# A change to a kernel

A Trainium2 kernel in raw Bass. Each change is traced through the code before it is run; then its result is given, and at the end why.

## The inputs

From the reference program:

~~~python
D_MODEL = 1024
BATCH = 1
SEQ = 1024
DEPTH = 1
DEC_BATCH = 8
DEC_SEQ = 4
PAST_LEN = 256
PAGE_SIZE = 128
N_HEADS = 8
HEAD_DIM = 64
ATT_DIM = N_HEADS * HEAD_DIM
IDX_HEADS = 8
IDX_DIM = 64
TOPK_MAX = 256
D_CONV = D_MODEL // 2
CONV_W = 31
D_FF = ((8 * D_MODEL // 3 + 255) // 256) * 256
ROPE_THETA = 10000.0
Q_BLOCK = 128
EPS = 1e-6
N_MOD = 9
NEG = -1e30
N_IN = 2 * D_CONV + 3 * ATT_DIM + IDX_HEADS * IDX_DIM + IDX_DIM + IDX_HEADS + 2 * D_MODEL
kernel_name = 'macaron_conv_dsa_hybrid_step'
_drawn_inputs = setup_inputs
def setup_inputs(seed: int = 0) -> dict:
    key = jax.random.key(seed)
    ks = iter(jax.random.split(key, 40))
    nrm = lambda shape, scale: jax.random.normal(next(ks), shape, jnp.float32) * scale
    n_pages = PAST_LEN // PAGE_SIZE
    n_pool = (DEC_BATCH * n_pages * 5) // 4
    perm = jax.random.permutation(next(ks), n_pool)[: DEC_BATCH * n_pages]
    page_table = perm.reshape(DEC_BATCH, n_pages).astype(jnp.int32)
    gain = lambda shape: 1.0 + nrm(shape, 0.1)
    return {
        'x_prompt': nrm((BATCH, SEQ, D_MODEL), 1.0),
        'x_sample': nrm((DEC_BATCH, DEC_SEQ, D_MODEL), 1.0),
        'cache_k': nrm((DEPTH, n_pool, PAGE_SIZE, N_HEADS, HEAD_DIM), 1.0),
        'cache_v': nrm((DEPTH, n_pool, PAGE_SIZE, N_HEADS, HEAD_DIM), 1.0),
        'cache_idx_k': nrm((DEPTH, n_pool, PAGE_SIZE, IDX_DIM), 1.0),
        'state_conv': nrm((DEPTH, DEC_BATCH, CONV_W - 1, D_CONV), 0.5),
        'page_table': page_table,
        'c_prompt': nrm((BATCH, D_MODEL), 1.0),
        'c_sample': nrm((DEC_BATCH, D_MODEL), 1.0),
        'w_ada': nrm((DEPTH, D_MODEL, N_MOD * D_MODEL), D_MODEL ** -0.5),
        'b_ada': nrm((DEPTH, N_MOD * D_MODEL), 0.01),
        'g_ffn1': gain((DEPTH, D_MODEL)),
        'w1_gate': nrm((DEPTH, D_MODEL, D_FF), D_MODEL ** -0.5),
        'w1_up': nrm((DEPTH, D_MODEL, D_FF), D_MODEL ** -0.5),
        'w1_down': nrm((DEPTH, D_FF, D_MODEL), D_FF ** -0.5),
        'g_mix': gain((DEPTH, D_MODEL)),
        'w_in': nrm((DEPTH, D_MODEL, N_IN), D_MODEL ** -0.5),
        'w_dw': nrm((DEPTH, CONV_W, D_CONV), CONV_W ** -0.5),
        'b_dw': nrm((DEPTH, D_CONV), 0.01),
        'ln_g': gain((DEPTH, D_CONV)),
        'ln_b': nrm((DEPTH, D_CONV), 0.01),
        'w_conv_out': nrm((DEPTH, D_CONV, D_MODEL), D_CONV ** -0.5),
        'w_attn_o': nrm((DEPTH, ATT_DIM, D_MODEL), ATT_DIM ** -0.5),
        'w_out': nrm((DEPTH, D_MODEL, D_MODEL), D_MODEL ** -0.5),
        'g_ffn2': gain((DEPTH, D_MODEL)),
        'w2_gate': nrm((DEPTH, D_MODEL, D_FF), D_MODEL ** -0.5),
        'w2_up': nrm((DEPTH, D_MODEL, D_FF), D_MODEL ** -0.5),
        'w2_down': nrm((DEPTH, D_FF, D_MODEL), D_FF ** -0.5),
        'g_final': gain((D_MODEL,)),
    }
def setup_inputs(seed=0):
    import zlib
    import numpy as np
    out = dict(_drawn_inputs(seed))
    spreads = {}
    factors = {'b_ada': 4.044, 'b_dw': 8.0, 'ln_b': 30.84}
    for name, (base, spread) in spreads.items():
        noise = np.random.default_rng([zlib.crc32(name.encode()), seed]).standard_normal(out[name].shape)
        drawn = base * np.exp(spread * noise) if base else spread * noise
        out[name] = __import__('jax').numpy.asarray(drawn.astype(out[name].dtype))
    for name, factor in factors.items():
        out[name] = (out[name] * factor).astype(out[name].dtype)
    return out
~~~

## The kernel

This version passes the check below. Parts that the changes do not touch are left out, as marked.

~~~python
from contextlib import ExitStack
import numpy as np
import concourse.bass as bass
from concourse import mybir
ALU = mybir.AluOpType
ACT = mybir.ActivationFunctionType
AX_X = mybir.AxisListType.X
F32 = mybir.dt.float32
F32R = mybir.dt.float32r
U32 = mybir.dt.uint32
I32 = mybir.dt.int32
P = 128
D = 1024
KD = D // P
SEQ = 1024
# ... lines 16 to 18 left out
TOK = SEQ + NSAMP
# ... lines 20 to 26 left out
H = 8
HD = 64
ATT = H * HD
D_CONV = 512
CW = 31
HIST = CW - 1
# ... lines 33 to 48 left out
T_Z = T_FFN1 + 6 * NPAIR
NZ = 41
T_MIX = T_Z + NZ
# ... lines 52 to 59 left out
ROW_BADA, ROW_G1, ROW_GM, ROW_G2, ROW_GF, ROW_LNG, ROW_LNB, ROW_BDW = 0, 72, 80, 88, 96, 104, 108, 112
NROWS = 116
C_ID, C_CAUSAL, C_SEL, C_SELT, C_EPS, C_HEAD = 0, 128, 256, 320, 576, 578
# ... lines 63 to 88 left out
def build(nc, a, out, consts, rope):
    no_layer = ("x_prompt", "x_sample", "page_table", "c_prompt", "c_sample", "g_final")
    L0 = {n: t[0] for n, t in a.items() if n not in no_layer}
    with ExitStack() as ctx:
        def sem(name):
            return ctx.enter_context(nc.semaphore(name))
        at = [16640]
        def place(name, shape, dt, offset=None):
            size = 4
            for s in shape[1:]:
                size *= s
            if offset is None:
                offset = at[0]
                at[0] += (size + 31) // 32 * 32
            assert offset + size <= 229368, (name, offset + size)
            return nc.alloc_sbuf_tensor_at(name, list(shape), dt, offset=offset)
        cst = place("cst", [P, NCONST], F32)
        ident = cst[:, C_ID:C_ID + P]
        eps = cst[:, C_EPS:C_EPS + 1]
        ones = place("ones", [P, P], F32)
        par = place("par", [P, NROWS], F32)
        taps = place("taps", [P, 4, CW], F32)
# ... lines 111 to 116 stand in the diff
        HB = at[0]
        assert HB + (3 * KD + 4) * TOK * 4 + 11264 + 32768 <= 229368
        NB = HB + KD * TOK * 4
        RB = NB + 2 * KD * TOK * 4
        h = place("h", [P, KD, TOK], F32, HB)
        nhi = place("nhi", [P, KD, TOK], F32R, NB)
        nlo = place("nlo", [P, KD, TOK], F32R, NB + KD * TOK * 4)
# ... lines 124 to 134 left out
        assert at[0] == HB
        at[0] = RB + 16896 + 4224 + 11264 + 32768
# ... lines 137 to 143 left out
        main = ctx.enter_context(nc.psum_tensor("main", [P, NBANK, 512], F32))
        aux = ctx.enter_context(nc.psum_tensor("aux", [P, 2, 512], F32))
        raw_ready = [sem(f"raw_ready{s}") for s in range(RING)]
        hi_done = sem("hi_done")
        split_done = sem("split_done")
# ... lines 149 to 172 left out
        ln_sem = {k: sem(f"ln_{k}") for k in ("sq", "mm", "sd", "rs", "ml", "af", "hi", "lo")}
# ... lines 174 to 180 left out
        def load_tile(sp, T, slot, loads):
            sp.wait_ge(split_done, T - RING + 1)
            for dst, src in loads(raw[:, slot]):
                sp.dma_start(dst, src).then_inc(raw_ready[slot], 16)
        def cols(w, c0, n=P):
            return lambda slot: [(slot.rearrange("p (k m) -> p k m", k=KD)[:, :, 0:n],
                                  w.rearrange("(k p) m -> p k m", p=P)[:, :, c0:c0 + n])]
        def split(pool, T, slot, turn, used):
# ... lines 189 to 193 left out
            pool.tensor_tensor(wlo[:, slot], raw[:, slot], whi[:, slot].bitcast(F32), ALU.subtract)\
                .then_inc(split_done, 1)
        def product(pe, bank, slot, chunks, hi, lo, m0, m=P, mstride=P, c0=0):
# ... lines 197 to 219 left out
        def ada_load(sp, g, slot, turn):
            sp.wait_ge(ada_mm, g + 1)
            sp.dma_start(ada_raw[:, slot], L0["w_ada"].rearrange("(k p) m -> p k m", p=P)
                         [:, :, bass.ts(g, 4 * P)]).then_inc(ada_in[slot], 16)
        NINIT = 1 + 1 + 1 + 18
        def pe_init(pe):
            pe.wait_ge(consts_in, 16)
            pe.wait_ge(rows_in, 11 * 16)
            pe.transpose(main[:, 0, 0:NROWS], prow[:, :], ident[0:NROWS, 0:NROWS]).then_inc(init_t, 1)
# ... lines 229 to 251 left out
        def dve_init(dve):
            dve.memset(ones[:, :], 1.0).then_inc(ones_set, 1)
            dve.wait_ge(init_t, 1)
            dve.tensor_copy(par[:, :], main[:, 0, 0:NROWS]).then_inc(init_e, 1)
            dve.wait_ge(init_t, 2)
            dve.tensor_copy(taps[:, :, :], main[:, 1, 0:4 * CW].rearrange("p (c k) -> p c k", c=4)).then_inc(init_e, 1)
# ... lines 258 to 325 left out
        def norm(q, i, after_act=None, after_dve=None, after_pe=None, beside=None):
# ... lines 327 to 348 left out
            def act(act):
# ... lines 350 to 354 left out
                for t in range(NTC):
# ... lines 356 to 363 left out
                    for half in range(2):
                        g = 2 * t + half
                        norm_wait(act, q, "ml", g + 1)
                        for c in range(4 * half, 4 * half + 4):
                            if i is None:
                                last = act.activation(tmp[:, c, :], tmp[:, c, :], ACT.Copy,
                                                      scale=par[:, ROW_GF + c:ROW_GF + c + 1])
                            else:
                                last = act.activation(tmp[:, c, 0:n], tmp[:, c, 0:n], ACT.Identity,
                                                      scale=a_of[:, c, 0:1], bias=b_of[:, c, 0:1])
# ... lines 374 to 432 left out
        def ffn(q, T0, A0, wg, wu, wd, i, nrm, with_ada):
# ... lines 434 to 459 left out
            def pe_up(pe, j, k, t):
                base = 3 * (k % 2)
                pe.wait_ge(split_done, T0 + 6 * j + k + 1)
# ... lines 463 to 469 left out
            def pe_step(pe, j, first):
# ... lines 471 to 480 left out
                for half in range(2):
# ... lines 482 to 485 left out
                    pe.wait_ge(split_done, T0 + 6 * j + 4 + half + 1)
# ... lines 487 to 514 left out
            def act(act):
                norm_wait(act, q, "lo", 6)
# ... lines 517 to 527 left out
            def dve(dve):
                with dve.Fori(0, NPAIR) as j:
# ... lines 530 to 539 left out
                    for d in range(24):
# ... lines 541 to 547 left out
                        if t == 2:
                            dve.tensor_tensor(small[:, c, :].rearrange("p (b s) -> p b s", b=NSEQ),
                                              main[:, d % NBANK, PLAST:TC].rearrange("p (b s) -> p b s", b=NSEQ),
                                              gate[:, c, 1:NCOND].unsqueeze(2).to_broadcast([P, NSEQ, SNEW]),
                                              ALU.mult).then_inc(f["samp"], 1)
# ... lines 553 to 563 left out
        conv_y = place("conv_y", [P, 4, TOK], F32, HB)
# ... lines 565 to 567 left out
        UB = RB + 36 * P * 4
        uext = place("uext", [P, 4, HIST + SEQ], F32, UB)
# ... lines 570 to 603 left out
        glu = sem("glu")
# ... lines 605 to 621 left out
        wprep = sem("wprep")
        idx_mm = sem("idx_mm")
        idx_act = sem("idx_act")
        idx_set = sem("idx_set")
# ... lines 626 to 631 stand in the diff
        PIECES = [(b, hh, c0, min(512, P * (b + 1) - c0)) for b in range(2, 8) for hh in range(H)
                  for c0 in range(0, P * (b + 1), 512)]
        PIECE0 = {b: [i for i, x in enumerate(PIECES) if x[0] == b][0] for b in range(2, 8)}
        def pieces(b, hh):
            return [(n, c0, w) for n, (bb, h_, c0, w) in enumerate(PIECES) if (bb, h_) == (b, hh)]
# ... lines 637 to 642 left out
        for b in range(3, 8):
            for hh in range(H):
                AFTER.setdefault(first + hh * BESIDE[b] // H, []).extend(pieces(b, hh))
# ... lines 646 to 648 left out
        assert first == 3 * (Z_LOOP - Z_Q)
        def m1_sp(sp):
# ... lines 651 to 662 left out
            for b in range(NSEQ):
                for pg in range(2):
                    page = sp.value_load(a["page_table"][b:b + 1, pg:pg + 1], min_val=0,
                                         max_val=L0["cache_idx_k"].shape[0] - 1)
                    sp.dma_start(ipage[:, 2 * b + pg, :].rearrange("p (t d) -> p t d", t=2),
                                 L0["cache_idx_k"][bass.ds(page, 1), :, :].rearrange("o p d -> (o p) d")
                                 .unsqueeze(1).to_broadcast([P, 2, HD])).then_inc(page_in, 16)
            norm_wait(sp, "m", "lo", 6)
# ... lines 671 to 676 left out
        def m1_pool(pool):
            def post(L):
                s = L % 2
                if Z_Q <= L < Z_V:
# ... lines 681 to 683 left out
                    pool.tensor_tensor(zsw[:, s, :], zsw[:, s, :], rot[:, 1, :], ALU.mult).then_inc(rope_b, 1)
                    pool.tensor_tensor(zraw[:, s, :], zraw[:, s, :], rot[:, 0, :], ALU.mult).then_inc(rope_b, 1)
                    pool.wait_ge(rope_b, 3 * n + 2)
                    pool.tensor_tensor(zraw[:, s, :], zraw[:, s, :], zsw[:, s, :], ALU.add).then_inc(rope_b, 1)
                elif Z_GLU <= L < Z_GATE and (L - Z_GLU) % 2:
                    c = (L - Z_GLU) // 2
                    pool.wait_ge(z_free, 6 + 3 * L + 3)
                    if c == 0:
                        pool.wait_ge(si_sel, 2)
                        pool.memset(uext[:, :, 0:HIST], 0.0).then_inc(uzero, 1)
                    pool.tensor_tensor(uext[:, c, HIST:], zraw[:, 1, 0:SEQ], zraw[:, 0, 0:SEQ], ALU.mult)\
                        .then_inc(glu, 1)
# ... lines 696 to 698 left out
                    pool.tensor_tensor(unew[:, c, :], zraw[:, 1, SEQ:TOK], zraw[:, 0, SEQ:TOK], ALU.mult)\
                        .then_inc(glu, 1)
                    pool.tensor_tensor(uext_s[:, c, :, HIST:],
                                       zraw[:, 1, SEQ:TOK].rearrange("p (b s) -> p b s", b=NSEQ),
                                       zraw[:, 0, SEQ:TOK].rearrange("p (b s) -> p b s", b=NSEQ), ALU.mult)\
                        .then_inc(glu, 1)
# ... lines 705 to 721 left out
        def z_product(pe, L, T, slot, V, parity, m=P, then=None, ts=range(NTC)):
            pe.wait_ge(split_done, T + 1)
# ... lines 724 to 729 left out
        def m1_pe(pe):
# ... lines 731 to 776 left out
            def score(n):
                b, hh, c0, w = PIECES[n]
                if n >= 2:
                    pe.wait_ge(idx_act, n - 1)
                lo = HD * (hh % 2)
# ... lines 782 to 810 left out
        def m1_act(act):
            act.wait_ge(h_out, 16)
            for L in range(Z_Q):
# ... lines 814 to 824 left out
                if L == 0:
                    act.wait_ge(wprep, 3)
                    act.dma_start(w_d.rearrange("b h s -> h b s"),
                                  kiw[64:72, SEQ:TOK].rearrange("h (b s) -> h b s", b=NSEQ)).then_inc(w_out_d, 16)
# ... lines 829 to 843 left out
            act.dma_start(out[4][0, 0].rearrange("(t p) d -> p t d", p=P), kw_tok[:, 0:8, 0:HD]).then_inc(ki_out, 16)
            act.dma_start(out[8][0].rearrange("b s d -> (b s) d"), kw_tok[0:NSAMP, 8, 0:HD]).then_inc(ki_out, 16)
            for b in range(NSEQ):
# ... lines 847 to 850 left out
                if b % 4 == 3:
# ... lines 852 to 854 left out
                    act.activation(rs[:, b // 4, :], main[:, b // 4 + 1, 0:SKEYS], ACT.Relu,
                                   scale=wra[:, b // 4:b // 4 + 1]).then_inc(si_r, 1)
            act.wait_ge(wprep, 3 + 3)
            def weigh(n):
                b, hh, c0, w = PIECES[n]
# ... lines 860 to 886 left out
            for c in range(4):
                L = Z_GLU + 2 * c
                if c:
                    act.wait_ge(glu, 3 * c)
                evac(act, zraw[:, 1, :], L, 0, ACT.Copy, then=weigh)
                evac(act, zraw[:, 0, :], L + 1, 0, ACT.Sigmoid, then=weigh)
            act.wait_ge(glu, 12)
# ... lines 894 to 905 left out
        def m1_dve(dve):
            norm_wait(dve, "m", "lo", 6)
            dve.memset(qib[:, :, :, :], 0.0).then_inc(si_prep, 1)
            dve.wait_ge(rope_tab, 32)
            for L in range(Z_Q):
# ... lines 911 to 913 left out
                dve.tensor_tensor(zsw[0:n, s, :], zsw[0:n, s, :], rot[0:n, 1, :], ALU.mult).then_inc(rope_a, 1)
                dve.wait_ge(z_free, 6 + 3 * L + 3)
                dve.tensor_tensor(dst, zraw[0:n, s, :], rot[0:n, 0, :], ALU.mult).then_inc(rope_a, 1)
                dve.wait_ge(rope_a, 3 * L + 2)
                dve.tensor_tensor(dst, dst, zsw[0:n, s, :], ALU.add).then_inc(rope_a, 1)
                if L == 3:
                    dve.wait_ge(kib_in, 16)
                    for i in range(2):
                        dve.tensor_copy(kis[0:HD, i, PAST:SKEYS], kiw[0:HD, SEQ:TOK]).then_inc(si_prep, 1)
                        dve.tensor_copy(kis[HD:P, i, PAST:SKEYS], ki_b[HD:P, SEQ:TOK]).then_inc(si_prep, 1)
                if L:
# ... lines 925 to 927 left out
                    for p in range(2):
                        r, hh = slice(HD * p, HD * p + HD), 2 * c + p
                        dve.tensor_copy(qib[r, c, :, SNEW * hh:SNEW * (hh + 1)],
                                        qi[r, c, SEQ:TOK].rearrange("p (b s) -> p b s", b=NSEQ)).then_inc(si_prep, 1)
            scale = float(np.float32((H * HD) ** -0.5))
            dve.wait_ge(wr_in, 16)
            dve.scalar_tensor_tensor(wra[:, :], wr[:, :], -1.0, wr[:, :], ALU.mult, ALU.max).then_inc(si_prep, 1)
            dve.tensor_scalar(wrs[:, :], wr[:, :], 0.0, 2.0 * scale, ALU.is_ge, ALU.mult).then_inc(si_prep, 1)
            dve.wait_ge(si_prep, 15)
            dve.tensor_scalar(wrs[:, :], wrs[:, :], scale, None, ALU.subtract).then_inc(si_prep, 1)
# ... lines 938 to 941 left out
            dve.tensor_scalar(wsgn[:, :, :], kw_tok[:, 0:8, HD:72], 0.0, 2.0 * scale, ALU.is_ge, ALU.mult).then_inc(wprep, 1)
            dve.wait_ge(wprep, 5)
            dve.tensor_scalar(wsgn[:, :, :], wsgn[:, :, :], scale, None, ALU.subtract).then_inc(wprep, 1)
# ... lines 945 to 975 left out
            for b in range(2, 8):
# ... lines 977 to 989 left out
                dve.tensor_scalar(scores, scores, IS_TAKEN, NEG, ALU.is_gt, ALU.mult).then_inc(tk, 1)
# ... lines 991 to 1001 left out
            dve.tensor_scalar(one_s[:, :], ki_b[0:NSAMP, SKEYS:2 * SKEYS], atf[:, 0:1], -NEG,
                              ALU.is_equal, ALU.mult).then_inc(tk, 1)
            dve.tensor_scalar(pick_s[:, :], pick_s[:, :], IS_TAKEN, NEG, ALU.is_gt, ALU.mult).then_inc(tk, 1)
            dve.wait_ge(tk, base + 5)
            dve.tensor_tensor(pick_s[:, :], pick_s[:, :], one_s[:, :], ALU.add).then_inc(tk, 1)
            dve.wait_ge(uzero, 1)
            dve.wait_ge(st_e, 2)
            dve.wait_ge(glu, 12)
            for c in range(4):
                ys_ = conv_y[:, c, SEQ:TOK]
                if c:
                    dve.wait_ge(cv, 6 * c - 1)
                for new in range(SNEW):
                    dve.tensor_tensor(conv_p[:, :, new, :], uext_s[:, c, :, new:new + CW],
                                      taps[:, c, :].unsqueeze(1).to_broadcast([P, NSEQ, CW]), ALU.mult)\
                        .then_inc(cv, 1)
                dve.wait_ge(cv, 6 * c + 4)
                dve.tensor_reduce(ys_, conv_p[:, :, :, :].rearrange("p b s k -> p (b s) k"), AX_X, ALU.add)\
                    .then_inc(cv, 1)
                dve.wait_ge(cv, 6 * c + 5)
                dve.tensor_scalar(ys_, ys_, par[:, ROW_BDW + c:ROW_BDW + c + 1], None, ALU.add).then_inc(cv, 1)
            conv_chunk(dve, 0)
        CV_DEC = 4 * 6
        CV_HALF = CV_DEC + 2 * CW
        def conv_chunk(dve, c, k0=0, k1=CW):
            if k0 == 0:
                conv_first(dve, c)
            with dve.Fori(max(k0, 1), k1) as k:
                dve.wait_ge(cv, CV_DEC + CW * c + k)
                conv_tap(dve, c, taps[:, c, bass.ds(k, 1)], bass.ds(k, SEQ))
        def conv_first(dve, c):
            dve.tensor_scalar(conv_y[:, c, 0:SEQ], uext[:, c, 0:SEQ], taps[:, c, 0:1],
                              par[:, ROW_BDW + c:ROW_BDW + c + 1], ALU.mult, ALU.add).then_inc(cv, 1)
        def conv_tap(dve, c, tap, at):
            y = conv_y[:, c, 0:SEQ]
            dve.scalar_tensor_tensor(y, uext[:, c, at], tap, y, ALU.mult, ALU.add).then_inc(cv, 1)
        qa = place("qa", [P, 4, TOK], F32, NB)
# ... lines 1039 to 1045 stand in the diff
        vraw = place("vraw", [P, 4, TOK], F32, HB + 16896)
        kpg = place("kpg", [P, 4, 2, ATT], F32, UB + 16896)
        vpg = [place(f"vpg{b}", [P, 2, ATT], F32, (HB if b < 4 else UB) + 16896 + 4096 * (b % 4)) for b in range(NSEQ)]
        conv_hi = place("conv_hi", [P, 4, TOK], F32R, UB)
# ... lines 1050 to 1056 stand in the diff
        qb = place("qb", [P, 4, NSEQ, 32], F32, NB + 61440)
# ... lines 1058 to 1065 stand in the diff
        gates = place("gates", [P, 2, 2, TOK], F32, RB)
        q_in, k_in, v_in = sem("q_in"), sem("k_in"), sem("v_in")
        kv_t, kv_e = sem("kv_t"), sem("kv_e")
        kst_out = [sem("kst_out0"), sem("kst_out1")]
        u_t, u_e, u_out = sem("u_t"), sem("u_e"), sem("u_out")
# ... lines 1071 to 1079 left out
        qk_mm, at_l, at_nb, at_e = sem("qk_mm"), sem("at_l"), sem("at_nb"), sem("at_e")
        pt_t, pt_e, pv_mm = sem("pt_t"), sem("pt_e"), sem("pv_mm")
        at_r, at_o, ot_mm, o_c = sem("at_r"), sem("at_o"), sem("ot_mm"), sem("o_c")
        at_m, o_h, o_l = sem("at_m"), sem("o_h"), sem("o_l")
        g_in = [sem("g_in0"), sem("g_in1")]
        mix_free, mix_a, mix_hi, mix_lo = sem("mix_free"), sem("mix_a"), sem("mix_hi"), sem("mix_lo")
        h_in = [sem("h_in0"), sem("h_in1")]
        out_free, out_s = sem("out_free"), sem("out_s")
# ... lines 1088 to 1101 stand in the diff
        def mix_load(m):
            def loads(slot):
                v = slot.rearrange("p (k m) -> p k m", k=KD)
                return [(v[:, 4 * i:4 * i + 4, :], w.rearrange("(k p) m -> p k m", p=P)[:, :, bass.ts(m, P)])
                        for i, w in enumerate((L0["w_conv_out"], L0["w_attn_o"]))]
            return loads
        def m2_sp(sp):
            for m in range(3):
                load_tile(sp, T_MIX + m, (T_MIX + m) % RING, mix_load(m))
# ... lines 1111 to 1121 left out
            sp.wait_ge(cv, CV_DEC)
# ... lines 1123 to 1128 left out
            sp.dma_start(ka[:, :, :], k_d).then_inc(k_in, 16)
            sp.dma_start(qa[:, :, :], q_d).then_inc(q_in, 16)
# ... lines 1131 to 1140 left out
            for m in range(3, KD):
                gate_load(sp, m - 3)
                load_tile(sp, T_MIX + m, (T_MIX + m) % RING, mix_load(m))
# ... lines 1144 to 1151 left out
        def gate_load(sp, m):
            if m < 2:
                sp.wait_ge(pt_t, len(PARTS))
            else:
                sp.wait_ge(mix_free, 3 + 3 * (m - 1))
            for i in range(2):
                sp.dma_start(gates[:, m % 2, i, :], gate_d[:, KD * i + m, :]).then_inc(g_in[m % 2], 16)
        def turn(T):
            return T // RING + len([x for x in range(T_MIX, T_MIX + KD) if x <= T and x % RING == T % RING])
# ... lines 1161 to 1166 stand in the diff
                T = T_OUT + m
                used = ACC_MIX + 6 * (KD - 3 + m) + 6 if m < 3 else ACC_OUT + 3 * (m - 3) + 3
                split(pool, T, T % RING, turn(T), used)
        def m2_pe(pe):
            pe.wait_ge(z_free, 6 + 3 * NZ)
            def turn_pages(b):
                pe.wait_ge(kp_in[b % 4], 32 * (b // 4 + 1))
                for pg in range(2):
                    if 2 * b + pg >= 2:
                        pe.wait_ge(kp_e, 2 * b + pg - 1)
                    for c in range(4):
                        last = pe.transpose(main[:, pg, bass.ts(c, P)], kpg[:, b % 4, pg, bass.ts(c, P)], ident)
# ... lines 1179 to 1183 left out
            for g in range(18):
                if g == 9:
                    pe.wait_ge(k_in, 16)
                t, src = g % 9, (vraw, ka)[g // 9]
# ... lines 1188 to 1193 left out
            pe.wait_ge(glu, 12)
# ... lines 1195 to 1197 left out
            last.then_inc(u_t, 1)
            for c in range(4):
                last = pe.transpose(main[0:NSAMP, 1, bass.ts(c, P)], unew[:, c, :], ident)
            last.then_inc(u_t, 1)
# ... lines 1202 to 1216 left out
            for half in range(2):
# ... lines 1218 to 1220 left out
                for k in range(3):
                    n = P if k < 2 else NSAMP
                    last = pe.transpose(main[0:n, 2, bass.ts(k, P)], ls[:, half, k * P:k * P + n], ident)
                last.then_inc(sp_t, 1)
            pe.wait_ge(sp_e, 4)
            for b in range(NSEQ):
                if b % 4 == 0:
                    pe.wait_ge(vp_in[b // 4], 32 * 4)
                rows = bass.ts(b % 4, 32)
# ... lines 1230 to 1234 left out
            for c in range(4):
                for half in range(2):
                    last = pe.matmul(main[:, 1, NSAMP * c:NSAMP * (c + 1)], osel[:, half, bass.ts(c, P)],
                                     cst[:, C_SEL + 32 * half:C_SEL + 32 * half + 32], start=(half == 0),
# ... lines 1239 to 1254 stand in the diff
                for i, (m, part) in enumerate(PARTS):
                    if m != n:
                        continue
# ... lines 1258 to 1278 stand in the diff
                for c in range(4):
# ... lines 1280 to 1294 stand in the diff
                for c in range(4):
                    last = pe.matmul(main[:, t, 0:TC], ones[:, :], conv_y[:, c, tcs(t)], start=(c == 0), stop=(c == 3))
                last.then_inc(ln_s, 1)
            for t in range(NTC):
                pe.wait_ge(ln_sem["sq"], t + 1)
                for c in range(4):
                    last = pe.matmul(main[:, 3 + t, 0:TC], ones[:, :], sqc[:, c, :], start=(c == 0), stop=(c == 3))
# ... lines 1302 to 1304 left out
            def mix_tile(T, slot, free):
                pe.wait_ge(split_done, T + 1)
                for i, (xh, xl) in ((1, (o_hi, o_lo)), (0, (conv_hi, conv_lo))):
                    for t in range(NTC):
                        if i == 1:
                            pe.wait_ge(mix_free, free + t + 1)
                        else:
                            pe.wait_ge(ln_sem["lo"], t + 1)
                        product(pe, main[:, (ACC_MIX + 2 * t + i) % NBANK, 0:TC], slot, range(4),
                                lambda c: xh[:, c, tcs(t)], lambda c: xl[:, c, tcs(t)], 0, c0=4 * i)\
# ... lines 1315 to 1321 left out
            def out_tile(T, k, m):
                back = (1, 3, 2)[k]
                pe.wait_ge(split_done, T + 1)
# ... lines 1325 to 1333 left out
        def m2_act(act):
# ... lines 1335 to 1364 left out
            for i, n in enumerate((HIST, NSAMP)):
                act.wait_ge(u_t, i + 1)
# ... lines 1367 to 1374 left out
            for half in range(2):
                act.wait_ge(ss, 8 * half + 2)
                act.activation(ls[:, half, :], main[:, 4 + half, 0:SKEYS], ACT.Exp, bias=nb[:, half:half + 1],
                               scale=HD ** -0.5, accum_out=sums[:, 0, half:half + 1]).then_inc(se, 1)
# ... lines 1379 to 1385 left out
            act.activation(o_hi[:, :, SEQ:TOK], main[:, 1, 0:4 * NSAMP].rearrange("p (c n) -> p c n", c=4), ACT.Copy)\
                .then_inc(so_e, 1)
            act.wait_ge(kst_out[0], 16 * 5)
            act.wait_ge(kst_out[1], 16 * 4)
            def turned(n):
# ... lines 1391 to 1407 stand in the diff
                    b, hh = n // H, n % H
# ... lines 1409 to 1418 stand in the diff
                        .then_inc(o_h, 1)
            for t in range(NTC):
                act.wait_ge(ln_y, t + 1)
                if t:
                    act.wait_ge(ln_sem["mm"], t)
                act.activation(sqc[:, :, :], conv_y[:, :, tcs(t)], ACT.Square).then_inc(ln_sem["sq"], 1)
                act.wait_ge(ln_sem["mm"], t + 1)
                act.activation(rstd_c[:, tcs(t)], main[:, 3 + t, 0:TC], ACT.Sqrt, scale=1.0 / D_CONV, bias=eps)\
                    .then_inc(ln_sem["sd"], 1)
            for t in range(NTC):
                act.wait_ge(ln_sem["ml"], t + 1)
                for c in range(4):
                    last = act.activation(conv_y[:, c, tcs(t)], conv_y[:, c, tcs(t)], ACT.Silu,
                                          scale=par[:, ROW_LNG + c:ROW_LNG + c + 1],
                                          bias=par[:, ROW_LNB + c:ROW_LNB + c + 1])
                last.then_inc(ln_sem["af"], 1)
                act.wait_ge(ln_sem["af"], t + 1)
                act.activation(conv_hi[:, :, tcs(t)], conv_y[:, :, tcs(t)], ACT.Copy).then_inc(ln_sem["hi"], 1)
# ... lines 1437 to 1442 left out
        def m2_dve(dve):
# ... lines 1444 to 1447 left out
            for c in range(4):
                for s in range(2):
                    dve.tensor_copy(kts[:, s, c, PAST:SKEYS], ka[:, c, SEQ:TOK]).then_inc(sa_q, 1)
                for p in range(2):
                    r, hh = slice(HD * p, HD * p + HD), 2 * c + p
                    dve.tensor_copy(qb[r, c, :, SNEW * hh:SNEW * (hh + 1)],
                                    qa[r, c, SEQ:TOK].rearrange("p (b s) -> p b s", b=NSEQ)).then_inc(sa_q, 1)
            conv_chunk(dve, 1, 0, 18)
            for half in range(2):
                dve.wait_ge(sl_mm, 4 * half + 4)
                dve.reduce_max(mx[:, half:half + 1], main[:, 4 + half, 0:SKEYS], AX_X).then_inc(ss, 1)
                dve.wait_ge(ss, 8 * half + 1)
                dve.tensor_scalar(nb[:, half:half + 1], mx[:, half:half + 1], -HD ** -0.5, None, ALU.mult)\
# ... lines 1461 to 1464 left out
                dve.tensor_scalar(ls[:, half, :], ls[:, half, :], rinv[:, 0, half:half + 1], None, ALU.mult)\
# ... lines 1466 to 1469 left out
            for half in range(2):
                dve.wait_ge(so_mm, 4 * half + 4)
                dve.tensor_tensor(osel[:, half, :].rearrange("p (h d) -> p h d", h=H),
                                  main[:, (3, 0)[half], :].rearrange("p (h d) -> p h d", h=H),
                                  cst[:, C_HEAD:C_HEAD + H].unsqueeze(2).to_broadcast([P, H, HD]), ALU.mult)\
                    .then_inc(so_s, 1)
# ... lines 1476 to 1504 stand in the diff
                    dve.wait_ge(at_r, b + 1)
                    if b:
# ... lines 1507 to 1522 stand in the diff
                dve.scalar_tensor_tensor(y, main[:, t, 0:TC].unsqueeze(1).to_broadcast([P, 4, TC]), -1.0 / D_CONV, y,
                                         ALU.mult, ALU.add).then_inc(ln_y, 1)
            for t in range(NTC):
                dve.wait_ge(ln_sem["sd"], t + 1)
                dve.reciprocal(rstd_c[:, tcs(t)], rstd_c[:, tcs(t)]).then_inc(ln_sem["rs"], 1)
                dve.wait_ge(ln_sem["rs"], t + 1)
                y = conv_y[:, :, tcs(t)]
                dve.tensor_tensor(y, y, rstd_c[:, tcs(t)].unsqueeze(1).to_broadcast([P, 4, TC]), ALU.mult)\
                    .then_inc(ln_sem["ml"], 1)
            dve.drain().then_inc(mix_free, 3)
            for t in range(NTC):
                dve.wait_ge(ln_sem["hi"], t + 1)
                dve.tensor_tensor(conv_lo[:, :, tcs(t)], conv_y[:, :, tcs(t)], conv_hi[:, :, tcs(t)].bitcast(F32),
                                  ALU.subtract).then_inc(ln_sem["lo"], 1)
            dve.wait_ge(o_l, 8)
            dve.drain().then_inc(mix_lo, 2)
            with dve.Fori(0, KD // 2) as i:
                for k in range(2):
                    dve.wait_ge(g_in[k], 32 * i + 32)
                    for t in range(NTC):
                        s = (3 * k + t) % 2
                        x, y = mixt[:, s, 0, :], mixt[:, s, 1, :]
                        at = 18 * i + 9 * k + 3 * t
# ... lines 1546 to 1549 left out
                        dve.tensor_tensor(y, main[:, (ACC_MIX + 2 * t + 1) % NBANK, 0:TC], gates[:, k, 1, tcs(t)],
                                          ALU.mult).then_inc(mix_free, 1)
                        dve.wait_ge(mix_free, 3 + 6 * i + 3 * k + t + 1)
                        dve.wait_ge(mix_a, at + 1)
                        dve.tensor_tensor(x, x, y, ALU.add).then_inc(mix_a, 2)
# ... lines 1555 to 1560 left out
            def out_tile(k, m, at):
                for t in range(NTC):
                    n = TC if t < 2 else PLAST
                    bank = main[:, 3 * (k % 2) + t, :]
                    dve.wait_ge(acc_done, ACC_OUT + at + t + 1)
# ... lines 1566 to 1575 left out
                    dve.scalar_tensor_tensor(hm[:, t * TC:t * TC + n], bank[:, 0:n], gm[:, 0:1],
                                             hm[:, t * TC:t * TC + n], ALU.mult, ALU.add).then_inc(out_free, 1)
# ... lines 1578 to 1658 left out
        def _(pool):
            pool.drain().then_inc(split_done, RING)
# ... lines 1661 to 1748 left out
~~~

## The check

Each version is built for the chip and then run in the instruction-level simulator with its race detector on. The run must end, and the outputs must be finite and agree with the reference within bounds. A version can fail by a data race, a semaphore race, a deadlock, NaN or inf, wrong values, a read of memory that it has not written, or a refusal by the build. The simulator fills memory that was never written with NaN and refuses most reads of bytes that still belong to an earlier tile.

## Change 1, to the kernel above

~~~diff
--- before.py
+++ after.py
@@ -111,6 +111,7 @@
         ada = place("ada", [P, ADA_TILES, NCOND], F32)
         mod_a = place("mod_a", [P, 3, KD, NCOND], F32)
         ccol = place("ccol", [P, KD, NCOND], F32)
+        RAW0 = at[0]
         raw = place("raw", [P, RING, 8 * P], F32)
         whi = place("whi", [P, RING, 8 * P], F32R)
         wlo = place("wlo", [P, RING, 8 * P], F32R)
@@ -626,6 +627,7 @@
         idx_sum = sem("idx_sum")
         tk = sem("tk")
         cv = sem("cv")
+        cv_prod, cv_sum = sem("cv_prod"), sem("cv_sum")
         uzero = sem("uzero")
         def off(b):
             return P * (b * (b + 1) // 2)
@@ -1039,7 +1041,7 @@
         ka = place("ka", [P, 4, TOK], F32, NB + 16896)
         vtok = place("vtok", [P, 8, ATT], F32, NB + 33792)
         vnew = place("vnew", [NSAMP, ATT], F32, NB + 50176)
-        lb = place("lb", [P, 2, SEQ], F32, NB + 52224)
+        lbs = [place("lb", [P, 2, SEQ], F32, NB + 50176), place("lb_raw", [P, 2, SEQ], F32, RAW0)]
         kts = place("kts", [P, 2, 4, SKEYS], F32, NB + 52224)
         sqc = place("sqc", [P, 4, TC], F32, NB + 52224)
         rstd_c = place("rstd_c", [P, TOK], F32, NB + 60416)
@@ -1050,7 +1052,7 @@
         conv_lo = place("conv_lo", [P, 4, TOK], F32R, HB)
         o_hi = place("o_hi", [P, 4, TOK], F32R, HB + 16896)
         o_lo = place("o_lo", [P, 4, TOK], F32R, UB + 16896)
-        pt = place("pt", [P, 2, 8, P], F32, UB + 33792)
+        pts4 = [place("pt", [P, 2, 8, P], F32, UB + 33792), place("pt_n", [P, 2, 8, P], F32, NB + 58368)]
         kst = place("kst", [P, 2, ATT], F32, UB + 33792)
         ust = place("ust", [NSAMP, 2, D_CONV], F32, UB + 37888)
         osel = place("osel", [P, 2, ATT], F32, UB + 33792)
@@ -1058,8 +1060,8 @@
         pts = place("pts", [P, 2, 3, P], F32, UB + 37888)
         otok = place("otok", [P, ATT], F32, UB + 41984)
         ls = place("ls", [P, 2, SKEYS], F32, UB + 41984)
-        mx = place("mx", [P, 2], F32, UB + 44320)
-        nb = place("nb", [P, 2], F32, UB + 44352)
+        mx = place("mx", [P, 4], F32, UB + 44320)
+        nb = place("nb", [P, 4], F32, UB + 44352)
         sums = place("sums", [P, 2, H], F32, UB + 44384)
         rinv = place("rinv", [P, 2, H], F32, UB + 44448)
         mixt = place("mixt", [P, 2, 2, TC], F32, UB + 33792)
@@ -1088,14 +1090,18 @@
         NQ = 8 * H
         PARTS = [(n, p) for n in range(NQ) for p in range(1 + (n // H >= 4))]
         LAST_PART = {n: max(i for i, x in enumerate(PARTS) if x[0] == n) + 1 for n in range(NQ)}
-        per_pair = [0, 0, 0, 1, 1, 2, 2, 2]
-        TAPS_AT, made = [], 0
-        for n in range(NQ):
-            TAPS_AT.append(range(made, min(made + per_pair[n // H], 2 * CW)))
-            made = TAPS_AT[-1].stop
-        assert made == 2 * CW
-        TAPS_AT += [[]] * 7
-        CV_TOTAL = CV_DEC + 4 * CW
+        POOL_TAPS = 20
+        DVE_TAPS = [(2, k) for k in range(CW)] + [(3, k) for k in range(POOL_TAPS, CW)]
+        TAPS_AT = [[] for n in range(NQ + 10)]
+        for i in range(len(DVE_TAPS)):
+            TAPS_AT[1 + 3 * i // 2].append(i)
+        conv_acc = place("conv_acc", [P, SEQ], F32, UB)
+        conv_tmp = place("conv_tmp", [P, SEQ], F32, UB + 4 * SEQ)
+        CV_TOTAL = CV_HALF + len(DVE_TAPS) + 1
+        def lb_of(n):
+            return lbs[n % 4 // 2][:, n % 2]
+        def pt_of(n):
+            return pts4[n % 4 // 2][:, n % 2]
         TK_SAMPLE = 1 + 6 * (2 * (TOPK // 8) + 1) + 2 * (TOPK_S // 8) + 6
         ZDONE = ACC_Z + 3 * NZ
         cond_gate = ada[:, 5 * KD:6 * KD, :]
@@ -1161,6 +1167,17 @@
         def m2_pool(pool):
             for m in range(KD):
                 T = T_MIX + m
+                if m == 3:
+                    pool.wait_ge(u_t, 2)
+                    pool.wait_ge(cv, CV_HALF)
+                    pool.tensor_scalar(conv_acc[:, :], uext[:, 3, 0:SEQ], taps[:, 3, 0:1], par[:, ROW_BDW + 3:ROW_BDW + 4],
+                                       ALU.mult, ALU.add).then_inc(cv_sum, 1)
+                    for k in range(1, POOL_TAPS):
+                        pool.wait_ge(cv_sum, k)
+                        pool.tensor_scalar(conv_tmp[:, :], uext[:, 3, k:k + SEQ], taps[:, 3, k:k + 1], None, ALU.mult)\
+                            .then_inc(cv_prod, 1)
+                        pool.wait_ge(cv_prod, k)
+                        pool.tensor_tensor(conv_acc[:, :], conv_acc[:, :], conv_tmp[:, :], ALU.add).then_inc(cv_sum, 1)
                 used = ACC_Z + 3 * (NZ - 3 + m) + 3 if m < 3 else ACC_MIX + 6 * (m - 3) + 6
                 split(pool, T, T % RING, turn(T), used)
             for m in range(KD):
@@ -1239,16 +1256,18 @@
                                      stop=(half == 1))
             last.then_inc(so_t, 1)
             pe.wait_ge(so_e, 2)
-            def logits(n):
-                b, hh = n // H, n % H
-                lo = HD * (hh % 2)
-                if n >= 2:
-                    pe.wait_ge(at_l, n - 1)
+            def logits(u):
+                b, hp = u // (H // 2), u % (H // 2)
+                if u:
+                    pe.wait_ge(at_l, 2 * u)
                 for c0 in range(0, P * (b + 1), 512):
                     w = min(512, P * (b + 1) - c0)
-                    last = pe.matmul(main[:, 2 * (n % 2) + c0 // 512, 0:w], qa[lo:lo + HD, hh // 2, bass.ts(b, P)],
-                                     ka[lo:lo + HD, hh // 2, c0:c0 + w], start=True, stop=True)
-                last.then_inc(qk_mm, 1)
+                    for s in range(2):
+                        r = slice(HD * s, HD * s + HD)
+                        last = pe.matmul(main[:, 2 * s + c0 // 512, 0:w], qa[r, hp, bass.ts(b, P)],
+                                         ka[r, hp, c0:c0 + w], start=True, stop=True)
+                        if c0 + w == P * (b + 1):
+                            last.then_inc(qk_mm, 1)
             def turn_weights(n):
                 b = n // H
                 pe.wait_ge(at_e, n + 1)
@@ -1258,21 +1277,23 @@
                     before = [j for j in range(i) if PARTS[j][1] == part]
                     if before:
                         pe.wait_ge(pt_e, before[-1] + 1)
-                    if part == 0 and n % H == 3 and n > H:
+                    if part == 0 and n % H == 4 and n > H:
                         pe.wait_ge(o_c, n // H)
                     for k in range(4 * part, min(4 * part + 4, b + 1)):
-                        last = pe.transpose(main[:, 4 + part, bass.ts(k % 4, P)], lb[:, n % 2, bass.ts(k, P)], ident)
+                        last = pe.transpose(main[:, 4 + part, bass.ts(k % 4, P)], lb_of(n)[:, bass.ts(k, P)], ident)
                     last.then_inc(pt_t, 1)
-            def values(n):
-                b, hh = n // H, n % H
-                pe.wait_ge(pt_e, LAST_PART[n])
-                if hh == 0 and b >= 2:
+            def values(u):
+                b, hp = u // (H // 2), u % (H // 2)
+                pe.wait_ge(pt_e, LAST_PART[2 * u + 1])
+                if hp == 0 and b >= 2:
                     pe.wait_ge(at_m, b - 1)
-                o = aux[HD * (hh % 2):HD * (hh % 2) + HD, b % 2, bass.ts(hh // 2, P)]
                 for k in range(b + 1):
-                    last = pe.matmul(o, vtok[:, k, bass.ts(hh, HD)], pt[:, n % 2, k, :],
-                                     start=(k == 0), stop=(k == b))
-                last.then_inc(pv_mm, 1)
+                    for s in range(2):
+                        last = pe.matmul(aux[HD * s:HD * s + HD, b % 2, bass.ts(hp, P)],
+                                         vtok[:, k, bass.ts(2 * hp + s, HD)], pt_of(2 * u + s)[:, k, :],
+                                         start=(k == 0), stop=(k == b))
+                        if k == b:
+                            last.then_inc(pv_mm, 1)
             def turn_sums(b, n):
                 pe.wait_ge(at_o, b + 1)
                 pe.wait_ge(pt_e, LAST_PART[n])
@@ -1280,15 +1301,17 @@
                     last = pe.transpose(main[:, 4, bass.ts(c, P)], otok[:, bass.ts(c, P)], ident)
                 last.then_inc(ot_mm, 1)
             logits(0)
-            for n in range(NQ + 3):
-                if n + 1 < NQ:
-                    logits(n + 1)
-                if 1 <= n <= NQ:
-                    values(n - 1)
-                if n < NQ:
-                    turn_weights(n)
-                if n % H == 2 and n > H:
-                    turn_sums(n // H - 1, min(n, NQ - 1))
+            for u in range(NQ // 2 + 2):
+                if u + 1 < NQ // 2:
+                    logits(u + 1)
+                if u < NQ // 2:
+                    turn_weights(2 * u)
+                if 1 <= u <= NQ // 2:
+                    values(u - 1)
+                if u < NQ // 2:
+                    turn_weights(2 * u + 1)
+                if u % 4 == 1 and u > 4:
+                    turn_sums(u // 4 - 1, min(2 * u + 1, NQ - 1))
             for t in range(NTC):
                 if t == 0:
                     pe.wait_ge(cv, CV_TOTAL)
@@ -1391,17 +1414,17 @@
                 for i, (m, part) in enumerate(PARTS):
                     if m != n:
                         continue
-                    if part == 0 and n >= 2:
-                        act.wait_ge(pv_mm, n - 1)
+                    if part == 0 and n >= 4:
+                        act.wait_ge(pv_mm, n - 3)
                     act.wait_ge(pt_t, i + 1)
                     k0, k1 = 4 * part, min(4 * part + 4, n // H + 1)
-                    act.activation(pt[:, n % 2, k0:k1, :],
+                    act.activation(pt_of(n)[:, k0:k1, :],
                                    main[:, 4 + part, 0:P * (k1 - k0)].rearrange("p (k n) -> p k n", n=P), ACT.Copy)\
                         .then_inc(pt_e, 1)
-            for n in range(NQ + 6):
-                if 1 <= n <= NQ:
-                    turned(n - 1)
-                if n % H == 3 and n > H:
+            for n in range(NQ + 8):
+                if 2 <= n < NQ + 2:
+                    turned(n - 2)
+                if n % H == 5 and n > H:
                     act.wait_ge(ot_mm, n // H)
                     act.activation(otok[:, :], main[:, 4, :], ACT.Copy).then_inc(o_c, 1)
                 if n < NQ:
@@ -1409,10 +1432,10 @@
                     act.wait_ge(at_nb, n + 1)
                     if hh == 0 and b >= 2:
                         act.wait_ge(at_r, b - 1)
-                    act.activation(lb[:, n % 2, 0:P * (b + 1)], lb[:, n % 2, 0:P * (b + 1)], ACT.Exp,
-                                   bias=nb[:, n % 2:n % 2 + 1], scale=HD ** -0.5,
+                    act.activation(lb_of(n)[:, 0:P * (b + 1)], lb_of(n)[:, 0:P * (b + 1)], ACT.Exp,
+                                   bias=nb[:, n % 4:n % 4 + 1], scale=HD ** -0.5,
                                    accum_out=sums[:, b % 2, hh:hh + 1]).then_inc(at_e, 1)
-                if n % H == 5 and n > H:
+                if n % H == 7 and n > H:
                     b = n // H - 1
                     act.wait_ge(at_m, b + 1)
                     act.activation(o_hi[:, :, bass.ts(b, P)], otok[:, :].rearrange("p (c n) -> p c n", c=4), ACT.Copy)\
@@ -1476,29 +1499,33 @@
             dve.wait_ge(so_e, 1)
             dve.tensor_tensor(o_lo[:, :, SEQ:TOK], main[:, 1, 0:4 * NSAMP].rearrange("p (c n) -> p c n", c=4),
                               o_hi[:, :, SEQ:TOK].bitcast(F32), ALU.subtract).then_inc(so_e, 1)
-            for n in range(NQ + 7):
+            dve.wait_ge(split_done, T_MIX + 3)
+            for n in range(NQ + 10):
                 if n < NQ:
                     b = n // H
                     w = P * (b + 1)
                     dve.wait_ge(qk_mm, n + 1)
-                    if n >= 2:
-                        dve.wait_ge(pt_t, LAST_PART[n - 2])
-                        dve.wait_ge(at_nb, n - 1)
-                    dve.tensor_tensor_reduce(lb[:, n % 2, 0:w],
+                    if n >= 4:
+                        dve.wait_ge(pt_t, LAST_PART[n - 4])
+                        dve.wait_ge(at_nb, n - 3)
+                    dve.tensor_tensor_reduce(lb_of(n)[:, 0:w],
                                              main[:, 2 * (n % 2):2 * (n % 2) + 2, :].rearrange("p a n -> p (a n)")[:, 0:w],
                                              pick[:, off(b):off(b + 1)], 1.0, 3 * NEG, ALU.add, ALU.max,
-                                             mx[:, n % 2:n % 2 + 1]).then_inc(at_l, 1)
+                                             mx[:, n % 4:n % 4 + 1]).then_inc(at_l, 1)
                     dve.wait_ge(at_l, n + 1)
-                    dve.tensor_scalar(nb[:, n % 2:n % 2 + 1], mx[:, n % 2:n % 2 + 1], -HD ** -0.5, None, ALU.mult)\
+                    dve.tensor_scalar(nb[:, n % 4:n % 4 + 1], mx[:, n % 4:n % 4 + 1], -HD ** -0.5, None, ALU.mult)\
                         .then_inc(at_nb, 1)
-                for j in TAPS_AT[n]:
-                    c, k = 2 + j % 2, j // 2
+                for i in TAPS_AT[n]:
+                    c, k = DVE_TAPS[i]
+                    dve.wait_ge(cv, CV_HALF + i)
                     if k == 0:
-                        conv_first(dve, c)
+                        conv_first(dve, 2)
+                    elif (c, k) == (3, POOL_TAPS):
+                        dve.tensor_scalar(conv_y[:, 3, 0:SEQ], uext[:, 3, k:k + SEQ], taps[:, 3, k:k + 1], None,
+                                          ALU.mult).then_inc(cv, 1)
                     else:
-                        dve.wait_ge(cv, CV_HALF + j - 1)
                         conv_tap(dve, c, taps[:, c, k:k + 1], slice(k, k + SEQ))
-                if n % H == 1 and n > H:
+                if n % H == 2 and n > H:
                     b = n // H - 1
                     dve.wait_ge(at_e, H * (b + 1))
                     dve.reciprocal(rinv[:, b % 2, :], sums[:, b % 2, :]).then_inc(at_r, 1)
@@ -1507,16 +1534,19 @@
                         dve.wait_ge(o_l, b)
                     dve.tensor_copy(otok[:, :].rearrange("p (h d) -> p h d", h=H),
                                     rinv[:, b % 2, :].unsqueeze(2).to_broadcast([P, H, HD])).then_inc(at_o, 1)
-                if n % H == 4 and n > H:
+                if n % H == 6 and n > H:
                     b = n // H - 1
                     dve.wait_ge(o_c, b + 1)
                     dve.wait_ge(pv_mm, H * (b + 1))
                     dve.tensor_tensor(otok[:, :], aux[:, b % 2, :], otok[:, :], ALU.mult).then_inc(at_m, 1)
-                if n % H == 6 and n > H:
-                    b = n // H - 1
+                if n % H == 0 and n > H:
+                    b = n // H - 2
                     dve.wait_ge(o_h, b + 1)
                     dve.tensor_tensor(o_lo[:, :, bass.ts(b, P)], otok[:, :].rearrange("p (c n) -> p c n", c=4),
                                       o_hi[:, :, bass.ts(b, P)].bitcast(F32), ALU.subtract).then_inc(o_l, 1)
+            dve.wait_ge(cv_sum, POOL_TAPS)
+            dve.wait_ge(cv, CV_TOTAL - 1)
+            dve.tensor_tensor(conv_y[:, 3, 0:SEQ], conv_y[:, 3, 0:SEQ], conv_acc[:, :], ALU.add).then_inc(cv, 1)
             for t in range(NTC):
                 dve.wait_ge(ln_s, t + 1)
                 y = conv_y[:, :, tcs(t)]
~~~

### Trace

1. Hunks in order.
 - `RAW0 = at[0]` names the base of `raw`.
 - New semaphores `cv_prod` and `cv_sum`.
 - `lb` becomes `lbs`: one pair at NB+50176 (was 52224), one over `raw`.
 - `pt` becomes `pts4`; the second pair sits at NB+58368.
 - `mx` and `nb` grow to 4 columns.
 - Tap tables: 20 taps of chunk 3 go to Pool, with `conv_acc` and `conv_tmp` at UB; `CV_TOTAL` is new.
 - `m2_pool` gains the tap loop at m == 3.
 - PE: `logits` and `values` work per head pair; `o_c` wait at n%H==4; new loop order.
 - Act: `turned` lags by 2; slots are n%4; block steps at 5 and 7.
 - DVE: a `split_done` wait; slots n%4; new taps; block steps at 2, 6 and 0; a final add.

2. Sizes. TOK = 1056, so HB to NB is 33792 bytes, and the NB region holds 67584. `lbs[0]` covers NB+50176..58368, `pt_n` NB+58368..66560, inside the region. `ls[:, half, k*P:k*P+n]` with n = 32 at k = 2 gives SKEYS = 288. So `kts` covers 52224..61440 and `qb` 61440..65536. `mx` ends at UB+44336, before `nb` at 44352; `nb` ends at 44368, before `sums` at 44384.

3. Does `lb_raw` collide with weight tiles? It takes 8192 bytes of `raw`. The `used` formula (tile m takes over from z tile NZ-3+m) makes RING 3, so `raw` is 12288 bytes. The startup `drain().then_inc(split_done, RING)` makes split T leave the count at T+1, consistent with `pe.wait_ge(split_done, T + 1)`. DVE waits `T_MIX + 3`, so mix tiles 0, 1 and 2 have been read. The next load into `raw` is that of T_MIX+3, which SP issues after `gate_load(sp, 0)` with `sp.wait_ge(pt_t, len(PARTS))`. That count is the last transpose reading `lb`, and closes the other side.

4. Does `lbs[0]` or `pt_n` overwrite live sample data? `kts` and `qb` feed the `sl_mm` products, which DVE waits for at `4 * half + 4`; the `so_mm` waits follow before the loop. `pt_n` is written by Act after a `pt_t` from PE, issued after those products; the skill page on TensorE says matmuls complete in program order. Later, `sqc` and `rstd_c` reuse these bytes after `ln_y` and `ln_sem["mm"]`, which PE reaches only after the last `values`.

5. `vnew` at NB+50176..52224 is newly covered, on partitions 0 to 31, by head 0 and head 4 of each group of four. PE reads of it belong to the sample value products, and `so_mm` 8 orders them. An output DMA out of `vnew` would need a completion wait that covers it. `kst_out` counts 5 and 4 are just the nine K tiles. The lines which store V are left out, and so is any wait on them. No printed line shows such a DMA. This stays an unresolved risk, not a finding.

6. Pool taps. `conv_acc` (UB..+4096) and `conv_tmp` (+4096..+8192) lie over `uext` chunk 0 (0..4216) and chunk 1 (4216..8432). Chunk 2 starts at 8432, chunk 3 at 12648, so neither is touched. Convolution reads of chunks 0 and 1 end at cv = CV_HALF = 24+62 = 86; the state transposes end at `u_t` 2. Pool waits for both. Inside: the first sum makes `cv_sum` 1; k = 1 waits 1, product makes `cv_prod` 1, add makes `cv_sum` 2; k = 19 ends at 20. Every product waits for the add that read `conv_tmp` before. The two pointer scalars are both F32 in SBUF, and no operand is in PSUM.

7. DVE taps. There are 31+11 = 42. Tap 0 lands at n = 1, tap 31 at 1+46 = 47, tap 41 at 1+61 = 62; the list has 74 entries. Tap i waits 86+i and adds one, so the 42nd leaves 128. `CV_TOTAL` = 86+42+1 = 129; the final add waits 128 and `cv_sum` 20, then makes 129, which PE awaits. Tap 31 is `(3, POOL_TAPS)`, a plain multiply initialising `conv_y` chunk 3; taps 20 to 30 and Pool's 0 to 19 with the bias cover each tap once. `conv_hi`, which overlays `conv_acc`, comes after `ln_s`, hence after that add.

8. `logits(u)`: s = 0 uses rows 0 to 63 and banks 0 and 1, s = 1 rows 64 to 127 and banks 2 and 3, so the two row tiles never share a bank. `at_l` 2u means that DVE has read both previous heads. `qk_mm` gets its two increments at the last chunk, s = 0 first; completion is in order.

9. `values(u)` interleaves two accumulation groups in one `aux` bank. Outputs are partitions 0..63 and 64..127, different quadrants. The skill page on PSUM says that `first_mm` clears bits only in the quadrants written and that groups in different quadrants are independent. Contraction is over all 128 rows for both. So the partial sums survive.

10. Slots. DVE at n = 4 waits `pt_t` LAST_PART[0], so head 0's `lb` is read and, through `at_e`, `nb[0]` too. Act at head 4 waits `pv_mm` 1, head 0's last use of its `pt` slot. Both recur with period 4.

11. Is there a cycle? PE at u = 6: `logits(7)` needs `at_l` 14, DVE n = 13, which needs only `logits(6)` from u = 5. `turn_weights(12)` needs `o_c` 1: Act n = 13 gives it after `ot_mm` 1, from `turn_sums(0, 11)` at u = 5. That needs `at_o` 1 (DVE n = 10) and `turned(11)`, which Act runs at n = 13 before waiting `ot_mm`. Then `values(5)` needs `turned(11)`, done; `turn_weights(13)` needs `turned(12)`, Act n = 14, which waits `pv_mm` 9, head 8, from `values(4)` at u = 5. No loop.

12. Block steps for b = 0: `at_r` and `at_o` at DVE 10, `o_c` at Act 13, `at_m` at DVE 14, `o_h` at Act 15, `o_l` at DVE 16. Block 1 rewrites `otok` at DVE 18 after `o_l` 1. Ends: DVE 66, 70 and 72 give b = 7 within range 74; Act 69 and 71 within 72; PE u = 33 gives `turn_sums(7, 63)` within 34. `values(31)` runs at u = 32. `aux` bank reuse waits `at_m` b-1 (b = 2: DVE 14, before PE u = 9 needs it).

13. Weighing. Every printed count, slot and bank closes. The riskiest new access is the `lb` write over `raw`, closed by `dve.wait_ge(split_done, T_MIX + 3)` and by the `pt_t` wait in `gate_load`. What remains is `vnew`: should a store of it be in flight with no wait that DVE follows, the detector would report a data race. Printed lines show no such store, so a pass is forecast, with that reserve.

Verdict before the run: it passes the check (chance of passing: 63 in 100).

### Result

The version passed the check. It also gave the right result on a Trainium2 chip.

## Why change 1 passed

A near version was refused by the build:

~~~text
ValueError: I-1763: Engine Pool is invalid for TensorScalarPtr instruction. Must be DVE. A scalar_tensor_tensor runs only on the Vector engine (DVE), and the compiler refuses the program. Use nc.vector.scalar_tensor_tensor
  line 1763, in kernel: build(nc, {n: ins[f"in_{n}"] for n in _INS}, outs, ins["in_consts"], ins["in_rope"])
  line 1675, in build: @block.gpsimd
  line 1680, in _: m2_pool(pool)
  line 1172, in m2_pool: pool.scalar_tensor_tensor(y, uext[:, 3, k:k + SEQ], taps[:, 3, k:k + 1], y,
~~~

From that version to this one (the hunks that bear on the fault; one other is left out):

~~~diff
--- before.py
+++ after.py
@@ -628,5 +628,5 @@
         tk = sem("tk")
         cv = sem("cv")
-        cv_pool = sem("cv_pool")
+        cv_prod, cv_sum = sem("cv_prod"), sem("cv_sum")
         uzero = sem("uzero")
         def off(b):
@@ -1091,6 +1091,12 @@
         PARTS = [(n, p) for n in range(NQ) for p in range(1 + (n // H >= 4))]
         LAST_PART = {n: max(i for i, x in enumerate(PARTS) if x[0] == n) + 1 for n in range(NQ)}
-        TAPS_AT = [[n // 2] if n % 2 and n // 2 < CW else [] for n in range(NQ)] + [[]] * 10
-        CV_TOTAL = CV_DEC + 3 * CW
+        POOL_TAPS = 20
+        DVE_TAPS = [(2, k) for k in range(CW)] + [(3, k) for k in range(POOL_TAPS, CW)]
+        TAPS_AT = [[] for n in range(NQ + 10)]
+        for i in range(len(DVE_TAPS)):
+            TAPS_AT[1 + 3 * i // 2].append(i)
+        conv_acc = place("conv_acc", [P, SEQ], F32, UB)
+        conv_tmp = place("conv_tmp", [P, SEQ], F32, UB + 4 * SEQ)
+        CV_TOTAL = CV_HALF + len(DVE_TAPS) + 1
         def lb_of(n):
             return lbs[n % 4 // 2][:, n % 2]
@@ -1163,13 +1169,14 @@
                 T = T_MIX + m
                 if m == 3:
-                    pool.wait_ge(glu, 12)
-                    pool.wait_ge(cv, CV_DEC)
-                    y = conv_y[:, 3, 0:SEQ]
-                    pool.tensor_scalar(y, uext[:, 3, 0:SEQ], taps[:, 3, 0:1], par[:, ROW_BDW + 3:ROW_BDW + 4],
-                                       ALU.mult, ALU.add).then_inc(cv_pool, 1)
-                    for k in range(1, CW):
-                        pool.wait_ge(cv_pool, k)
-                        pool.scalar_tensor_tensor(y, uext[:, 3, k:k + SEQ], taps[:, 3, k:k + 1], y,
-                                                  ALU.mult, ALU.add).then_inc(cv_pool, 1)
+                    pool.wait_ge(u_t, 2)
+                    pool.wait_ge(cv, CV_HALF)
+                    pool.tensor_scalar(conv_acc[:, :], uext[:, 3, 0:SEQ], taps[:, 3, 0:1], par[:, ROW_BDW + 3:ROW_BDW + 4],
+                                       ALU.mult, ALU.add).then_inc(cv_sum, 1)
+                    for k in range(1, POOL_TAPS):
+                        pool.wait_ge(cv_sum, k)
+                        pool.tensor_scalar(conv_tmp[:, :], uext[:, 3, k:k + SEQ], taps[:, 3, k:k + 1], None, ALU.mult)\
+                            .then_inc(cv_prod, 1)
+                        pool.wait_ge(cv_prod, k)
+                        pool.tensor_tensor(conv_acc[:, :], conv_acc[:, :], conv_tmp[:, :], ALU.add).then_inc(cv_sum, 1)
                 used = ACC_Z + 3 * (NZ - 3 + m) + 3 if m < 3 else ACC_MIX + 6 * (m - 3) + 6
                 split(pool, T, T % RING, turn(T), used)
@@ -1510,10 +1516,14 @@
                     dve.tensor_scalar(nb[:, n % 4:n % 4 + 1], mx[:, n % 4:n % 4 + 1], -HD ** -0.5, None, ALU.mult)\
                         .then_inc(at_nb, 1)
-                for k in TAPS_AT[n]:
+                for i in TAPS_AT[n]:
+                    c, k = DVE_TAPS[i]
+                    dve.wait_ge(cv, CV_HALF + i)
                     if k == 0:
                         conv_first(dve, 2)
+                    elif (c, k) == (3, POOL_TAPS):
+                        dve.tensor_scalar(conv_y[:, 3, 0:SEQ], uext[:, 3, k:k + SEQ], taps[:, 3, k:k + 1], None,
+                                          ALU.mult).then_inc(cv, 1)
                     else:
-                        dve.wait_ge(cv, CV_HALF + k)
-                        conv_tap(dve, 2, taps[:, 2, k:k + 1], slice(k, k + SEQ))
+                        conv_tap(dve, c, taps[:, c, k:k + 1], slice(k, k + SEQ))
                 if n % H == 2 and n > H:
                     b = n // H - 1
@@ -1535,4 +1545,7 @@
                     dve.tensor_tensor(o_lo[:, :, bass.ts(b, P)], otok[:, :].rearrange("p (c n) -> p c n", c=4),
                                       o_hi[:, :, bass.ts(b, P)].bitcast(F32), ALU.subtract).then_inc(o_l, 1)
+            dve.wait_ge(cv_sum, POOL_TAPS)
+            dve.wait_ge(cv, CV_TOTAL - 1)
+            dve.tensor_tensor(conv_y[:, 3, 0:SEQ], conv_y[:, 3, 0:SEQ], conv_acc[:, :], ALU.add).then_inc(cv, 1)
             for t in range(NTC):
                 dve.wait_ge(ln_s, t + 1)
~~~

The easiest place to break is the Pool tap loop, which moves a fused multiply-add from DVE to Pool. The near version wrote `pool.scalar_tensor_tensor(y, uext[:, 3, k:k + SEQ], ...)`, and the build answered "Engine Pool is invalid for TensorScalarPtr instruction. Must be DVE." That rule comes from the message.

This version splits the step: `pool.tensor_scalar(conv_tmp[:, :], ...)`, then `pool.tensor_tensor(conv_acc[:, :], conv_acc[:, :], conv_tmp[:, :], ALU.add)`. The run shows that both build on Pool, the `tensor_scalar` with pointer scalars included.

The split needs two buffers in `uext` chunks 0 and 1. They end at byte 8192, below chunk 2 at 8432. `pool.wait_ge(cv, CV_HALF)`, 24 + 62 = 86, covers the convolution's reads there; `pool.wait_ge(u_t, 2)` is the printed guard for the state transposes, some of whose lines are left out. `cv_prod` and `cv_sum` order each product and add.

DVE makes the other 11 taps of chunk 3. `dve.wait_ge(cv_sum, POOL_TAPS)` and `dve.wait_ge(cv, CV_TOTAL - 1)`, 20 and 128, precede the final add, which makes 129, the value PE awaits.

The trace in hindsight. The forecast was right. Step 6 decided it on order and space, but it checked only scalar dtype and PSUM, leaving open whether Pool may run the instructions; the build settles that.

Step 5 is false at "head 0 and head 4 of each group of four": slot 0 serves n % 4 == 0, so heads 0 and 4 of each eight. Step 11 is false at "needs only logits(6)": DVE n = 13 also waits `pt_t` LAST_PART[9] and `at_nb` 10, and comes after the `at_e` 8 wait at n = 10. All are met by u = 5, so its conclusion stands.

Step 1's "`CV_TOTAL` is new" holds only for its value: the name stood before, as `CV_DEC + 4 * CW`, 148.

Step 3's RING of 3 and its account of the `drain` rest on left-out lines, as does step 5's reading of `kst_out`. The pass settles the `vnew` doubt for the simulator's race detector.

To carry over. When a fused multiply-add moves from DVE to Pool, check that Pool accepts that instruction; if it is split into a product and an add, check that the temporaries' old readers are waited for and each partial sum is joined once.
